# Reordering of weight splits, the block take and the deferred SiLU halves in the ScalarE convolution loop

A Trainium2 kernel in raw Bass, reviewed for correctness before it was run.

## The reference

~~~python
import jax, jax.numpy as jnp
from jax import lax
import numpy as np
D_MODEL = 2048
BATCH = 1
SEQ = 256
DEPTH = 2
D_MIX = D_MODEL
ATT_GROUPS = ((128, 1), (512, 4), (2048, 16))
N_ATT_GROUPS = len(ATT_GROUPS)
ATT_WIDTH = D_MIX // 4
ATT_HEAD_DIM = 64
ATT_HEADS = ATT_WIDTH // ATT_HEAD_DIM
ATT_QKV = N_ATT_GROUPS * ATT_WIDTH
ROT_DIM = ATT_HEAD_DIM // 4
ROPE_THETA = 500000.0
ATT_BLOCK = 128
SGU_WIDTH = D_MIX // 4
SGU_GROUPS = 4
SGU_GROUP_DIM = SGU_WIDTH // SGU_GROUPS
SGU_CHUNK = 128
MLSTM_WIDTH = D_MIX - ATT_WIDTH - SGU_WIDTH
MLSTM_HEADS = 4
MLSTM_HEAD_DIM = MLSTM_WIDTH // MLSTM_HEADS
MLSTM_CHUNK = 128
CONV_WIDTH = 4
LN_EPS = 1e-5
SPLIT_SIZES = (
    ATT_QKV, ATT_QKV, ATT_QKV, ATT_WIDTH,
    SGU_WIDTH, SGU_WIDTH, SGU_WIDTH,
    MLSTM_WIDTH, MLSTM_WIDTH, MLSTM_WIDTH,
    MLSTM_WIDTH, MLSTM_WIDTH,
    MLSTM_HEADS, MLSTM_HEADS,
)
D_IN = sum(SPLIT_SIZES)
kernel_name = 'hybrid_dilated_attn_sgu_mlstm_deepnorm'
F32 = jnp.float32
def split_columns(z):
    idx, acc = [], 0
    for s in SPLIT_SIZES[:-1]:
        acc += s
        idx.append(acc)
    return jnp.split(z, idx, axis=-1)
def layer_norm(x, g, b):
    xf = x.astype(F32)
    mu = xf.mean(-1, keepdims=True)
    var = jnp.square(xf - mu).mean(-1, keepdims=True)
    return ((xf - mu) * lax.rsqrt(var + LN_EPS) * g + b).astype(x.dtype)
def head_norm(h, g):
    B, S, _ = h.shape
    hh = h.reshape(B, S, MLSTM_HEADS, MLSTM_HEAD_DIM)
    mu = hh.mean(-1, keepdims=True)
    var = jnp.square(hh - mu).mean(-1, keepdims=True)
    return ((hh - mu) * lax.rsqrt(var + LN_EPS)).reshape(B, S, MLSTM_WIDTH) * g
def rope_tables(positions):
    half = ROT_DIM // 2
    inv_freq = ROPE_THETA ** (-jnp.arange(half, dtype=F32) * 2.0 / ROT_DIM)
    ang = positions.astype(F32)[..., None] * inv_freq
    return jnp.cos(ang)[:, :, None, :], jnp.sin(ang)[:, :, None, :]
def apply_partial_rope(t, cos, sin):
    half = ROT_DIM // 2
    tr = t[..., :ROT_DIM].astype(F32)
    t1, t2 = tr[..., :half], tr[..., half:]
    rot = jnp.concatenate([t1 * cos - t2 * sin, t2 * cos + t1 * sin], axis=-1)
    return jnp.concatenate([rot.astype(t.dtype), t[..., ROT_DIM:]], axis=-1)
def dilated_window_attention(q, k, v, window, dilation):
    B, S, H, hd = q.shape
    reach = window // dilation
    L = S // dilation
    nb = -(-L // ATT_BLOCK)
    Lp = nb * ATT_BLOCK
    def to_sub(t):
        t = t.astype(F32).reshape(B, L, dilation, H, hd).transpose(0, 2, 3, 1, 4)
        t = jnp.pad(t, ((0, 0), (0, 0), (0, 0), (0, Lp - L), (0, 0)))
        return t.reshape(B, dilation, H, nb, ATT_BLOCK, hd)
    def with_prev(t):
        prev = jnp.pad(t, ((0, 0), (0, 0), (0, 0), (1, 0), (0, 0), (0, 0)))[:, :, :, :-1]
        return jnp.concatenate([prev, t], axis=4)
    qb, kb, vb = to_sub(q), to_sub(k), to_sub(v)
    kw, vw = with_prev(kb), with_prev(vb)
    s = jnp.einsum('bdhnqc,bdhnkc->bdhnqk', qb, kw) * (hd ** -0.5)
    qi = jnp.arange(ATT_BLOCK)[:, None] + ATT_BLOCK
    ki = jnp.arange(2 * ATT_BLOCK)[None, :]
    dist = qi - ki
    band = (dist >= 0) & (dist <= reach)
    blk_ids = jnp.arange(nb)[:, None, None]
    valid = band[None] & ((blk_ids > 0) | (ki >= ATT_BLOCK)[None])
    s = jnp.where(valid, s, -jnp.inf)
    m = s.max(-1, keepdims=True)
    p = jnp.exp(s - m)
    l = p.sum(-1, keepdims=True)
    o = jnp.einsum('bdhnqk,bdhnkc->bdhnqc', p, vw) / l
    lse = (m + jnp.log(l))[..., 0]
    o = o.reshape(B, dilation, H, Lp, hd)[:, :, :, :L].transpose(0, 3, 1, 2, 4).reshape(B, S, H, hd)
    lse = lse.reshape(B, dilation, H, Lp)[..., :L].transpose(0, 3, 1, 2).reshape(B, S, H)
    return o, lse
def spatial_gating(u, v, ln_g, ln_b, w_s, b_s):
    B, S, _ = v.shape
    v = layer_norm(v, ln_g, ln_b)
    nc = S // SGU_CHUNK
    vc = v.reshape(B, nc, SGU_CHUNK, SGU_GROUPS, SGU_GROUP_DIM)
    w = w_s * jnp.tril(jnp.ones((SGU_CHUNK, SGU_CHUNK), dtype=w_s.dtype))
    mixed = jnp.einsum('gts,bcsgk->bctgk', w, vc) + b_s.T[None, None, :, :, None]
    return u * mixed.reshape(B, S, SGU_WIDTH)
def causal_depthwise_conv(x, w, b):
    y = lax.conv_general_dilated(
        x, w[:, None, :], window_strides=(1,), padding=[(CONV_WIDTH - 1, 0)],
        dimension_numbers=('NWC', 'WIO', 'NWC'), feature_group_count=x.shape[-1])
    return y + b
def mlstm_chunkwise(q, k, v, ig, lf):
    B, H, S, d = q.shape
    L = MLSTM_CHUNK
    nc = S // L
    def chunks(t):
        return jnp.moveaxis(t.reshape(B, H, nc, L, *t.shape[3:]), 2, 0)
    xs = (chunks(q), chunks(k), chunks(v), chunks(ig), chunks(lf))
    causal = jnp.tril(jnp.ones((L, L), dtype=bool))
    def step(carry, inp):
        C, n, m = carry
        qc, kc, vc, ic, fc = inp
        b = jnp.cumsum(fc, axis=-1)
        g = b[..., -1]
        D = jnp.where(causal, b[..., :, None] - b[..., None, :] + ic[..., None, :], -jnp.inf)
        m_inter = b + m[..., None]
        m_t = jnp.maximum(D.max(-1), m_inter)
        inter = jnp.exp(m_inter - m_t)
        sc = jnp.einsum('bhtd,bhsd->bhts', qc, kc) * jnp.exp(D - m_t[..., None])
        num = jnp.einsum('bhts,bhsd->bhtd', sc, vc) + inter[..., None] * jnp.einsum('bhtk,bhkv->bhtv', qc, C)
        den = sc.sum(-1) + inter * jnp.einsum('bhtk,bhk->bht', qc, n)
        h = num / jnp.maximum(jnp.abs(den), jnp.exp(-m_t))[..., None]
        a = g[..., None] - b + ic
        m_new = jnp.maximum(g + m, a.max(-1))
        decay = jnp.exp(g + m - m_new)
        wts = jnp.exp(a - m_new[..., None])
        C = decay[..., None, None] * C + jnp.einsum('bhs,bhsk,bhsv->bhkv', wts, kc, vc)
        n = decay[..., None] * n + jnp.einsum('bhs,bhsk->bhk', wts, kc)
        return (C, n, m_new), h
    init = (jnp.zeros((B, H, d, d), F32), jnp.zeros((B, H, d), F32), jnp.full((B, H), -jnp.inf, F32))
    _, hs = lax.scan(step, init, xs)
    return jnp.moveaxis(hs, 0, 2).reshape(B, H, S, d)
def mixer_sublayer(x, cos, sin, w_in, sgu_ln_g, sgu_ln_b, w_spatial, b_spatial,
                   conv_w, conv_b, b_igate, b_fgate, head_norm_g, w_out):
    B, S, _ = x.shape
    (aq, ak, av, ag, su, sv, sg, mq, mk, mv, mo, mg, mi, mf) = split_columns(x @ w_in)
    nh = N_ATT_GROUPS * ATT_HEADS
    aq = apply_partial_rope(aq.reshape(B, S, nh, ATT_HEAD_DIM), cos, sin)
    ak = apply_partial_rope(ak.reshape(B, S, nh, ATT_HEAD_DIM), cos, sin)
    av = av.reshape(B, S, nh, ATT_HEAD_DIM)
    outs, lses = [], []
    for gi, (window, dilation) in enumerate(ATT_GROUPS):
        hs = slice(gi * ATT_HEADS, (gi + 1) * ATT_HEADS)
        o, lse = dilated_window_attention(aq[:, :, hs], ak[:, :, hs], av[:, :, hs], window, dilation)
        outs.append(o)
        lses.append(lse)
    wts = jax.nn.softmax(jnp.stack(lses), axis=0)
    att = jnp.einsum('gbsh,gbshc->bshc', wts, jnp.stack(outs)).reshape(B, S, ATT_WIDTH).astype(x.dtype)
    sgu = spatial_gating(jax.nn.gelu(su, approximate=False), jax.nn.gelu(sv, approximate=False),
                         sgu_ln_g, sgu_ln_b, w_spatial, b_spatial)
    qk = jax.nn.silu(causal_depthwise_conv(jnp.concatenate([mq, mk], axis=-1), conv_w, conv_b))
    mq, mk = jnp.split(qk, 2, axis=-1)
    def heads(t):
        return t.astype(F32).reshape(B, S, MLSTM_HEADS, MLSTM_HEAD_DIM).transpose(0, 2, 1, 3)
    ig = (mi.astype(F32) + b_igate).transpose(0, 2, 1)
    lf = jax.nn.log_sigmoid(mf.astype(F32) + b_fgate).transpose(0, 2, 1)
    h = mlstm_chunkwise(heads(mq), heads(mk) * (MLSTM_HEAD_DIM ** -0.5), heads(mv), ig, lf)
    h = h.transpose(0, 2, 1, 3).reshape(B, S, MLSTM_WIDTH) * jax.nn.sigmoid(mo.astype(F32))
    ml = head_norm(h, head_norm_g).astype(x.dtype)
    mix = jnp.concatenate([att * jax.nn.silu(ag), sgu * jax.nn.silu(sg), ml * jax.nn.silu(mg)], axis=-1)
    return (mix @ w_out).astype(x.dtype)
def setup_inputs(seed: int = 0) -> dict:
    key = jax.random.key(seed)
    ks = jax.random.split(key, 16)
    beta = (8.0 * DEPTH) ** -0.25
    x = jax.random.normal(ks[0], (BATCH, SEQ, D_MODEL), F32)
    positions = jnp.broadcast_to(jnp.arange(SEQ, dtype=jnp.int32)[None, :], (BATCH, SEQ))
    w_in = jax.random.normal(ks[1], (DEPTH, D_MODEL, D_IN), F32) * D_MODEL ** -0.5
    sgu_ln_g = 1.0 + 0.1 * jax.random.normal(ks[2], (DEPTH, SGU_WIDTH), F32)
    sgu_ln_b = 0.1 * jax.random.normal(ks[3], (DEPTH, SGU_WIDTH), F32)
    w_spatial = jax.random.normal(ks[4], (DEPTH, SGU_GROUPS, SGU_CHUNK, SGU_CHUNK), F32) * SGU_CHUNK ** -0.5
    b_spatial = 1.0 + 0.1 * jax.random.normal(ks[5], (DEPTH, SGU_GROUPS, SGU_CHUNK), F32)
    conv_w = jax.random.normal(ks[6], (DEPTH, CONV_WIDTH, 2 * MLSTM_WIDTH), F32) * CONV_WIDTH ** -0.5
    conv_b = 0.01 * jax.random.normal(ks[7], (DEPTH, 2 * MLSTM_WIDTH), F32)
    b_igate = 0.1 * jax.random.normal(ks[8], (DEPTH, MLSTM_HEADS), F32)
    b_fgate = jnp.linspace(3.0, 6.0, MLSTM_HEADS, dtype=F32)[None, :] + 0.1 * jax.random.normal(ks[9], (DEPTH, MLSTM_HEADS), F32)
    head_norm_g = 1.0 + 0.1 * jax.random.normal(ks[10], (DEPTH, MLSTM_WIDTH), F32)
    w_out = jax.random.normal(ks[11], (DEPTH, D_MIX, D_MODEL), F32) * (D_MIX ** -0.5) * beta
    ln_g = 1.0 + 0.1 * jax.random.normal(ks[12], (DEPTH, D_MODEL), F32)
    ln_b = 0.1 * jax.random.normal(ks[13], (DEPTH, D_MODEL), F32)
    return {'x': x, 'positions': positions, 'w_in': w_in, 'sgu_ln_g': sgu_ln_g, 'sgu_ln_b': sgu_ln_b,
            'w_spatial': w_spatial, 'b_spatial': b_spatial, 'conv_w': conv_w, 'conv_b': conv_b,
            'b_igate': b_igate, 'b_fgate': b_fgate, 'head_norm_g': head_norm_g, 'w_out': w_out,
            'ln_g': ln_g, 'ln_b': ln_b}
def reference(x, positions, w_in, sgu_ln_g, sgu_ln_b, w_spatial, b_spatial, conv_w, conv_b,
              b_igate, b_fgate, head_norm_g, w_out, ln_g, ln_b):
    alpha = (2.0 * DEPTH) ** 0.25
    cos, sin = rope_tables(positions)
    for l in range(DEPTH):
        y = mixer_sublayer(x, cos, sin, w_in[l], sgu_ln_g[l], sgu_ln_b[l], w_spatial[l], b_spatial[l],
                           conv_w[l], conv_b[l], b_igate[l], b_fgate[l], head_norm_g[l], w_out[l])
        x = layer_norm(alpha * x + y, ln_g[l], ln_b[l])
    return x
_drawn_inputs = setup_inputs
def setup_inputs(seed=0):
    import zlib
    import numpy as np
    out = dict(_drawn_inputs(seed))
    spreads = {}
    factors = {'sgu_ln_g': 7.908,
     'sgu_ln_b': 8.0,
     'b_spatial': 5.623,
     'conv_b': 8.0,
     'b_igate': 64.0,
     'head_norm_g': 2.72}
    for name, (base, spread) in spreads.items():
        noise = np.random.default_rng([zlib.crc32(name.encode()), seed]).standard_normal(out[name].shape)
        drawn = base * np.exp(spread * noise) if base else spread * noise
        out[name] = __import__('jax').numpy.asarray(drawn.astype(out[name].dtype))
    for name, factor in factors.items():
        out[name] = (out[name] * factor).astype(out[name].dtype)
    return out
~~~

## The kernel before

This version passed the check below.

Parts that the change does not touch are left out, as marked.

~~~python
from contextlib import ExitStack
import concourse.bass as bass
from concourse import mybir
F32, F32R, I32 = mybir.dt.float32, mybir.dt.float32r, mybir.dt.int32
ALU, ACT, AX = mybir.AluOpType, mybir.ActivationFunctionType, mybir.AxisListType
P = 128
DEPTH, SEQ, D = 2, 256, 2048
TT = SEQ // P
KT = D // P
BW = 512
KC = 2
CH = KT // KC
RING = 4
GROUPS, HEADS, HD = 3, 8, 64
DILATION = (1, 4, 16)
WINDOW = (128, 512, 2048)
PAIRS = HEADS // 2
ORDER = (1, 2, 0)
NCOMP = 2
RES = 4
LEN = SEQ // RES
SLOTS = TT * PAIRS
QUADRANTS = ((0, 0), (1, 0), (0, 1), (1, 1))
ROT = 8
ROPE_THETA = 500000.0
MH, MD = 4, 256
SG, SGD = 4, 128
NG = 2 * MH
EPS = 1e-5
ALPHA = (2.0 * DEPTH) ** 0.25
SCALE = HD ** -0.5
MSCALE = MD ** -0.5
NEG = -3.0e38
N_PARAMS = 9
AQ, AK, AV, AG, SU, SV, SGATE, MQ, MK, MV, MO, MG = 0, 3, 6, 9, 10, 11, 12, 13, 15, 17, 19, 21
KH = D // 2
GATE_PIECES = {(0, 1): 2, (0, 2): 2, (1, 0): 2, (1, 1): 2, (1, 2): 2, (2, 0): 2, (2, 1): 2, (2, 2): 2}
N_LOOP = 1
N_SU, N_SV, N_CONV, N_MV, N_MG1, N_SG, N_OUT = 13, 14, 15, 19, 21, 22, 23
NBLK = 27
Q_GATES, Q_SU, Q_SV, Q_CONV, Q_MV, Q_MG1, Q_SG, Q_OUT = 13, 14, 15, 16, 20, 22, 23, 24
QBLK = 28
OUT_ORDER = (0, 1, 4, 5, 6, 7, 2, 3)
XP = D // BW
PIECES = ((0, 1), (1, 1), (0, 0), (1, 0), (2, 1), (2, 0), (3, 1), (3, 0))
UNITS = tuple((c, 1, 2) for c in range(4)) + tuple((c, 0, 1) for c in range(4)) + tuple((c, 0, TT) for c in range(4, CH))
AHEAD = (0, N_LOOP, N_OUT + XP - 1)
# ... lines 48 to 54 left out
def hybrid_layers(nc, x, x_t, positions, w_in, gate_w, w_out, gate_bias, sgu_g, sgu_b, w_spatial, b_spatial,
                  conv_w, conv_b, head_g, ln_g, ln_b, ln_b_t, out):
    with ExitStack() as ctx:
        def sb(name, shape, dt=F32):
            return ctx.enter_context(nc.sbuf_tensor(name, shape, dt))
        def sem(name):
            return ctx.enter_context(nc.semaphore(name))
# ... lines 62 to 70 left out
        with nc.sbuf_tensor("ahead", [P, 2, RING, KC, BW], F32R) as ahead:
# ... lines 72 to 89 left out
        TURNED = (0, 2)
        BY_PE = (1, 3)
# ... lines 92 to 143 left out
        v_dram = nc.dram_tensor("v_dram", (DEPTH, NCOMP, SEQ, BW), F32, kind="Internal").ap()
        o_dram = nc.dram_tensor("o_dram", (DEPTH, SEQ, BW), F32, kind="Internal").ap()
        stat_dram = nc.dram_tensor("stat_dram", (DEPTH, SEQ, 2 * HEADS), F32, kind="Internal").ap()
        gmax_dram = nc.dram_tensor("gmax_dram", (DEPTH, MH, SEQ), F32, kind="Internal").ap()
# ... lines 148 to 159 left out
        ps = [ctx.enter_context(nc.psum_tensor(f"ps{i}", [P, BW], F32)) for i in range(8)]
# ... lines 161 to 608 left out
        def _(act):
            own = Own(act, own_act)
            A = nc.scalar.activation
            act.dma_start(xt_raw[:, 0:KC, :], x_t[:, 0:KC, :]).then_inc(xt_landed[0], 16)
            act.sem_inc(z_act, 1)
            for l in range(DEPTH):
# ... lines 615 to 632 left out
                        A(xT_hi[:, order[u] * KC:(order[u] + 1) * KC, :],
                          ps[4 + u % 4][:].rearrange("p (k t) -> p k t", k=KC), ACT.Copy).then_inc(xt_hi, 1)
                if l == 0:
                    for k in range(KC):
                        act.wait_ge(xt_landed[0], 16)
                        x_hi = A(xT_hi[:, k, :], xt_raw[:, k, :], ACT.Copy)
                        x_hi.then_inc(first_hi, 1) if k == 0 else x_hi.then_inc(xt_hi, 1)
                        act.wait_ge(first_landed[k], 16)
                        f = A(hi_of(0, 0)[:, k], w_raw[:, 0, k], ACT.Copy)
                        f.then_inc(first_hi, 1) if k == 0 else f.then_inc(w_hi_done, 1)
                    for c in range(1, CH):
                        k = slice(c * KC, (c + 1) * KC)
                        act.wait_ge(xt_landed[c], 16)
                        A(xT_hi[:, k, :], xt_raw[:, k, :], ACT.Copy).then_inc(xt_hi, 1)
                        split(0, c, c + 1)
                    act.dma_start(pos_i[:], positions[0].rearrange("(t p) -> p t", p=P),
                                  allow_slow_non_contiguous=True).then_inc(pos_landed, 16)
                    for i in range(XP):
                        c = slice(i * BW, (i + 1) * BW)
                        act.dma_start(xres[:, :, c], x[0, :, c].rearrange("(t p) n -> p t n", p=P)
                                      ).then_inc(x_landed[i], 16)
                else:
                    for c in range(5, CH):
                        split(0, c, c + 1)
                        affine(l, c + 3)
                    affine(l, len(UNITS) - 1)
                split(N_LOOP, 0, RING)
                for g in range(GROUPS):
                    n0, q0 = N_LOOP + g * 4, g * 4 + 1
                    pair, comp = l * PAIRS, l * NCOMP + g
                    qk = l * (GROUPS * 2) + g * 2
                    def take(n, s, dst):
                        act.wait_ge(w_used, used(l, n, -1))
                        src = ps[2 * s][:]
                        if len(dst.shape) == 4:
                            src = src.rearrange("p (q h d) -> p q h d", q=PAIRS, h=2)
                        A(dst, src, ACT.Copy).then_inc(z_act, 1)
                    def moved(which, first, last):
                        act.wait_ge(turned, qk + which + 1)
                        for i in range(first, last):
                            u, f = i // 4, i % 4
                            src = zT[which][u * 32:(u + 1) * 32]
                            dst = (qT, kT)[which][f * 32:(f + 1) * 32]
                            if g < NCOMP:
                                mv_ = A(dst.rearrange("p m (r t u i) -> p u t (m r) i", r=RES, t=TT, u=4)[:, u],
                                        src.rearrange("p (t f q i) -> p f t q i", t=TT, f=4, i=8)[:, f], ACT.Copy)
                            else:
                                mv_ = A(dst.rearrange("p m (t u s) -> p u t m s", t=TT, u=4)[:, u],
                                        src.rearrange("p (t m f s) -> p f t m s", t=TT, m=PAIRS, f=4)[:, f], ACT.Copy)
                        if last == 16:
                            mv_.then_inc(qkT_act, 1)
                    def comp_exponentials():
                        act.wait_ge(comp_masked, comp + 1)
                        e = arena[:, 3072:4096]
                        A(e, e, ACT.Exp, scale=SCALE).then_inc(comp_probs, 1)
                    def comp_probs_moved(first, last):
                        act.wait_ge(comp_turned, comp + 1)
                        for i in range(first, last):
                            u, f = i // 4, i % 4
                            e = A(pTC[f * 32:(f + 1) * 32, :, u * 32:(u + 1) * 32],
                                  zp[u * 32:(u + 1) * 32].rearrange("p (s f i) -> p f s i", s=SLOTS, f=4)[:, f], ACT.Copy)
                        if last == 16:
                            e.then_inc(comp_pT_act, 1)
                    def comp_output_copy(comp):
                        act.wait_ge(comp_pv, comp + 1)
                        A(og[:].rearrange("p j (q h d) -> p (j q) h d", q=PAIRS, h=2)[:, :, 0, :],
                          ps[6][:].rearrange("p (s d) -> p s d", s=SLOTS), ACT.Copy).then_inc(comp_og_act, 1)
                    def exponentials(p):
                        act.wait_ge(masked, pair + p + 1)
                        for h in range(2):
                            for t, cols in ((0, slice(0, P)), (1, slice(P, 3 * P))):
                                e = A(pr[:, p % 2, h, cols], pr[:, p % 2, h, cols], ACT.Exp, scale=SCALE,
                                      bias=nmax[:, t, 2 * p + h:2 * p + h + 1],
                                      accum_out=ssum[:, t, 2 * p + h:2 * p + h + 1])
                        e.then_inc(probs, 1)
                    def prob_copy(p):
                        act.wait_ge(pT_ps, pair + p + 1)
                        A(pT[p % 2][:, 0, :], ps[4 + 2 * (p % 2)][:, 0:3 * P], ACT.Copy).then_inc(pT_act, 1)
                    def output_copy(p):
                        act.wait_ge(pv_done, pair + p + 1)
                        A(og[:, :, 2 * p * HD:(2 * p + 1) * HD],
                          ps[4 + 2 * (p % 2)][:, 3 * P:4 * P].rearrange("p (t c) -> p t c", t=TT), ACT.Copy).then_inc(og_act, 1)
                    if l and g == 1:
                        act.wait_ge(x_full, l * TT)
                    take(n0, 0, store[:, g, 0, :])
                    if g == 0:
                        split(n0, 4, 8)
                    else:
                        split(n0, 4, 7)
                        comp_output_copy(comp - 1)
                        act.wait_ge(mdiff_done, l * GROUPS + g)
                        A(factor[:], mdiff[:], ACT.Exp, scale=SCALE).then_inc(factor_done, 1)
                        split(n0, 7, 8)
                    split(n0 + 1, 0, 4)
                    if l == 0 and g == 0:
                        act.wait_ge(tables, 1)
                        A(sincos[:], ang[:], ACT.Sin).then_inc(tables, 1)
                    take(n0 + 1, 1, z[:, 0, 0, :])
                    split(n0 + 1, 4, 8)
                    for i in range(4):
                        split(n0 + 2, i, i + 1)
                        moved(0, 4 * i, 4 * i + 4)
                    take(n0 + 2, 0, z[:, 1, 0, :])
                    split(n0 + 2, 4, 8)
                    split(n0 + 3, 0, 1)
                    moved(1, 0, 8)
                    split(n0 + 3, 1, 2)
                    moved(1, 8, 16)
                    split(n0 + 3, 2, 3)
                    if g < NCOMP:
                        take(n0 + 3, 1, vS[:, 0])
                        split(n0 + 3, 3, 6)
                        comp_exponentials()
                        split(n0 + 3, 6, 7)
                        for i in range(4):
                            split(*((n0 + 3, 7, 8) if i == 0 else (n0 + 4, i - 1, i)))
                            comp_probs_moved(4 * i, 4 * i + 4)
                        split(n0 + 4, 3, 4)
                        continue
                    take(n0 + 3, 1, vA[:, 0, :])
                    split(n0 + 3, 3, 5)
                    exponentials(0)
                    split(n0 + 3, 5, 6)
                    exponentials(1)
                    prob_copy(0)
                    split(n0 + 3, 6, 8)
                    prob_copy(1)
                    split(n0 + 4, 0, 1)
                    exponentials(2)
                    output_copy(0)
                    exponentials(3)
                    output_copy(1)
                    split(n0 + 4, 1, 2)
                    prob_copy(2)
                    split(n0 + 4, 2, 3)
                    take(N_SU, 0, mix[:, 0, 2 * BW:3 * BW])
                    prob_copy(3)
                    split(n0 + 4, 3, 5)
                    output_copy(2)
                    output_copy(3)
                    act.wait_ge(mdiff_done, l * GROUPS + g + 1)
                    A(factor[:], mdiff[:], ACT.Exp, scale=SCALE).then_inc(factor_done, 1)
                def take(n, s, dst):
                    act.wait_ge(w_used, used(l, n, -1))
                    src = ps[2 * s][:]
                    if len(dst.shape) == 3:
                        src = src.rearrange("p (h d) -> p h d", d=MD)
                    A(dst, src, ACT.Copy).then_inc(z_act, 1)
                act.wait_ge(z_act, taken_act(l, Q_SU - 2))
                act.sem_inc(z_act, 1)
                split(N_SU, 5, 7)
                act.wait_ge(g_dve, l * 2 + 1)
                own(A(gtmp, gtmp, ACT.Exp, scale=-1.0))
                A(gtmp, gtmp, ACT.Ln, bias=one[0:MH, :]).then_inc(g_act, 1)
                split(N_SU, 7, 8)
                split(N_SV, 0, 1)
                act.wait_ge(g_dve, l * 2 + 2)
                act.dma_start(gmax_dram[l], gmax).then_inc(gmax_stored, 16)
                A(gem[:], gm, ACT.Exp, scale=-1.0).then_inc(g_act, 1)
                split(N_SV, 1, 2)
                act.wait_ge(gmax_stored, (l + 1) * 16)
                act.dma_start(gbc, gmax_dram[l].rearrange("h t -> (h t)").partition_broadcast(P).rearrange("p (h t) -> p h t", h=MH)
                              ).then_inc(gbc_landed, 16)
                split(N_SV, 2, 4)
                take(N_SV, 0, su[:, 0, :])
                split(N_SV, 4, 6)
                act.wait_ge(decay_dve, l + 1)
                A(decay[:], decay[:], ACT.Exp, scale=-1.0).then_inc(decay_act, 1)
                split(N_SV, 6, 8)
                split(N_CONV, 0, 4)
                take(N_CONV, 1, sv[:, 0, :])
                act.wait_ge(z_act, taken_act(l, Q_SV))
                act.wait_ge(z_dve, taken_dve(l, Q_SV))
                own(A(sv[:], sv[:], ACT.Gelu))
                A(su[:], su[:], ACT.Gelu).then_inc(gelu_done, 1)
                split(N_CONV, 4, 6)
                act.wait_ge(sv_stats, l + 1)
                A(rstd[:, 0, :, 0], mv[:, :, 0, 1], ACT.Sqrt, bias=eps[:]).then_inc(sv_root, 1)
                split(N_CONV, 6, 8)
                def conv_moved(i, first, last):
                    act.wait_ge(conv_turned, l * len(TURNED) + TURNED.index(i) + 1)
                    for k in range(first, last):
                        u, f = k // 4, k % 4
                        mv_ = A(cR[f * 32:(f + 1) * 32].rearrange("p m (t u s) -> p u t m s", t=TT, u=4)[:, u],
                                cT[u * 32:(u + 1) * 32].rearrange("p (t m f s) -> p f t m s", t=TT, m=PAIRS, f=4)[:, f],
                                ACT.Copy)
                    if last == 16:
                        own(mv_)
                def conv_biased(i, src):
                    for hf in range(2):
                        for t in range(2):
                            m = 4 * i + 2 * hf + t
                            y = A(conv_y[:, hf, t, :], src(hf, t), ACT.Identity,
                                  bias=cb[:, m:m + 1], scale=cw[:, m, 3:4])
                        y.then_inc(conv_bias, 1)
                def conv_silued(i, hf):
                    act.wait_ge(conv_done, l * 8 + 2 * i + hf + 1)
                    A(qkT[:, 4 * i + 2 * hf:4 * i + 2 * hf + 2, :], conv_y[:, hf], ACT.Silu).then_inc(conv_silu, 1)
                for i in range(4):
                    n = N_CONV + 1 + i
                    for hf in range(2):
                        split(n, 2 * hf, 2 * hf + 2)
                        if i - 1 in TURNED:
                            conv_silued(i - 1, hf)
                    take(n, i % 2, z[:, i % 2, 0, :])
                    if i in TURNED:
                        for k in range(4):
                            split(n, 4 + k, 5 + k)
                            conv_moved(i, 4 * k, 4 * k + 4)
                        conv_biased(i, lambda hf, t: cR[:, 2 * hf + t, :])
                    else:
                        split(n, 4, 6)
                        act.wait_ge(conv_ps, l * len(BY_PE) + BY_PE.index(i) + 1)
                        conv_biased(i, lambda hf, t: ps[4 + hf][:, t * SEQ:(t + 1) * SEQ])
                        for hf in range(2):
                            split(n, 6 + hf, 7 + hf)
                            conv_silued(i, hf)
                    if i == 0:
                        A(mix[:, :, 0:BW], store[:, 0], ACT.Silu).then_inc(ag_silu, 1)
                    if i == 1:
                        A(mix[:, :, 2 * BW:3 * BW], mix[:, :, 2 * BW:3 * BW], ACT.Silu).then_inc(mg_silu, 1)
                n = N_MV + 1
                split(n, 0, 4)
                act.wait_ge(mix_att, l + 1)
                take(n, 0, vM[:, 0, 0:2, 0:MD])
                split(n, 4, 8)
                split(N_MG1, 0, 4)
                take(N_MG1, 1, vM[:, 0, 2:4, 0:MD])
                A(store[:, 1:3], store[:, 1:3], ACT.Sigmoid).then_inc(mo_sigmoid, 1)
                split(N_MG1, 4, 8)
                split(N_SG, 0, 2)
                act.wait_ge(h_done, (l + 1) * MH)
                A(rstd[:, 0], mv[:, :, :, 1], ACT.Sqrt, bias=eps[:]).then_inc(h_root, 1)
                split(N_SG, 2, 4)
                act.wait_ge(w_used, used(l, N_SG, -1))
                A(mix[:, 0, 3 * BW:4 * BW], ps[0][:], ACT.Silu).then_inc(z_act, 1)
                act.wait_ge(z_dve, taken_dve(l, Q_MG1))
                A(mix[:, 1, 3 * BW:4 * BW], mix[:, 1, 3 * BW:4 * BW], ACT.Silu).then_inc(mg_silu, 1)
                split(N_SG, 4, 8)
                operand(N_OUT, RING, CH, OUT_ORDER, 0, 2)
                split(N_OUT, 0, 4)
                operand(N_OUT, RING, CH, OUT_ORDER, 2, 4)
                act.wait_ge(w_used, used(l, N_OUT, -1))
                A(mix[:, 0, BW:2 * BW], ps[2][:], ACT.Silu)
                A(mix[:, 1, BW:2 * BW], ps[3][:], ACT.Silu).then_inc(z_act, 1)
                operand(N_OUT, RING, CH, OUT_ORDER, 4, CH)
                for i in range(1, D // BW):
                    split(N_OUT + i, 0, 8)
                A(spare[:], eps[:], ACT.Sqrt)
                def root(i, t):
                    act.wait_ge(ln_stats, l * TT + i + 1)
                    A(rstd[:, 0, t, 0:1], mv[:, t, 0, 1:2], ACT.Sqrt, bias=eps[:]).then_inc(ln_root, 1)
                def scale_piece(p, t):
                    act.wait_ge(ln_rstd, l * TT + (1 if t else 2))
                    act.wait_ge(centred, l * len(PIECES) + PIECES.index((p, t)) + 1)
                    c = xres[:, t, p * BW:(p + 1) * BW]
                    A(c, c, ACT.Copy, scale=rstd[:, 1, t, 0:1]).then_inc(scaled, 1)
                if l == DEPTH - 1:
                    root(0, 1)
                    root(1, 0)
                else:
                    split(0, 0, 1, l + 1)
                    root(0, 1)
                    scale_piece(0, 1)
                    split(0, 1, 2, l + 1)
                    scale_piece(1, 1)
                    affine(l + 1, 0)
                    affine(l + 1, 1)
                    split(0, 2, 4, l + 1)
                    affine(l + 1, 2)
                    affine(l + 1, 3)
                    split(0, 4, 5, l + 1)
                    root(1, 0)
                    scale_piece(0, 0)
                    scale_piece(1, 0)
                    affine(l + 1, 4)
                    affine(l + 1, 5)
                    scale_piece(2, 1)
                    affine(l + 1, 6)
                    affine(l + 1, 7)
                    scale_piece(2, 0)
                    scale_piece(3, 1)
                    scale_piece(3, 0)
        @block.vector
        def _(dve):
            own = Own(dve, own_dve)
            V = nc.vector
            TS, TTn, STT = V.tensor_scalar, V.tensor_tensor, V.scalar_tensor_tensor
            V.memset(eps[:], EPS)
            V.memset(zeros[:], 0.0)
            V.memset(one[:], 1.0)
            V.memset(ones[:], 1.0)
            dve.sem_inc(w_lo_done, RING)
            dve.sem_inc(z_dve, 2)
            dve.sem_inc(og_dve, 1)
            for l in range(DEPTH):
                def split(n, c0, c1, l=l):
                    for c in range(c0, c1):
                        dve.wait_ge(w_hi_done, (l * NBLK + n) * CH + c + 1)
                        TTn(lo_of(n, c), w_raw[:, c % RING], hi_of(n, c).bitcast(F32),
                            ALU.subtract).then_inc(w_lo_done, 1)
                def affine(l, i):
                    if i == 0:
                        dve.wait_ge(lnb_t_landed, 16)
                    c, t0, t1 = UNITS[i]
                    dve.wait_ge(xa_hi, (l - 1) * len(UNITS) + i + 1)
                    for j in range(KC):
                        k, at = c * KC + j, j * (t1 - t0) * P
                        f = STT(xT_lo[:, k, t0 * P:t1 * P], ps[4 + i % 4][:, at:at + (t1 - t0) * P],
                                lnb_t[:, l - 1, k:k + 1], xT_hi[:, k, t0 * P:t1 * P].bitcast(F32),
                                ALU.add, ALU.subtract)
                    f.then_inc(xt_lo, 1)
                def operand(n, c0, first, order, u0=0, u1=CH):
                    for u in range(u0, u1):
                        if u >= c0:
                            split(n, u, u + 1)
                        dve.wait_ge(xt_hi, (l + 1) * CH + u + 1)
                        k = slice(order[u] * KC, (order[u] + 1) * KC)
                        TTn(xT_lo[:, k, :], ps[4 + u % 4][:].rearrange("p (k t) -> p k t", k=KC),
                            xT_hi[:, k, :].bitcast(F32), ALU.subtract).then_inc(xt_lo, 1)
                def take(n, s, dst):
                    dve.wait_ge(w_used, used(l, n, -1))
                    src = ps[2 * s + 1][:]
                    if len(dst.shape) == 4:
                        src = src.rearrange("p (q h d) -> p q h d", q=PAIRS, h=2)
                    if len(dst.shape) == 3:
                        src = src.rearrange("p (h d) -> p h d", d=MD)
                    V.tensor_copy(dst, src).then_inc(z_dve, 1)
                if l == 0:
                    for k in range(KC):
                        if k == 0:
                            dve.wait_ge(first_hi, 1)
                        else:
                            dve.wait_ge(xt_hi, 1)
                        x_lo = TTn(xT_lo[:, k, :], xt_raw[:, k, :], xT_hi[:, k, :].bitcast(F32), ALU.subtract)
                        x_lo.then_inc(first_lo, 1) if k == 0 else x_lo.then_inc(xt_lo, 1)
                        if k == 0:
                            dve.wait_ge(first_hi, 2)
                        else:
                            dve.wait_ge(w_hi_done, 1)
                        f = TTn(lo_of(0, 0)[:, k], w_raw[:, 0, k], hi_of(0, 0)[:, k].bitcast(F32), ALU.subtract)
                        f.then_inc(first_lo, 1) if k == 0 else f.then_inc(w_lo_done, 1)
                    for c in range(1, CH):
                        k = slice(c * KC, (c + 1) * KC)
                        dve.wait_ge(xt_hi, c + 1)
                        TTn(xT_lo[:, k, :], xt_raw[:, k, :], xT_hi[:, k, :].bitcast(F32), ALU.subtract
                            ).then_inc(xt_lo, 1)
                        split(0, c, c + 1)
                else:
                    for c in range(5, CH):
                        affine(l, c + 3)
                        split(0, c, c + 1)
                    affine(l, len(UNITS) - 1)
                split(N_LOOP, 0, RING)
                for g in range(GROUPS):
                    n0, q0 = N_LOOP + g * 4, g * 4 + 1
                    pair, comp = l * PAIRS, l * NCOMP + g
                    qk = l * (GROUPS * 2) + g * 2
                    def turn(which):
                        dve.wait_ge(roped, qk + which + 1)
                        if g == NCOMP:
                            V.transpose(zT[which], z[:, which].rearrange("p t c -> p (t c)")).then_inc(turned, 1)
                            return
                        for t in range(TT):
                            f = V.transpose(zT[which][:, t * BW:(t + 1) * BW].rearrange("p (b r i) -> p b i r", r=RES, i=8),
                                            z[:, which, t].rearrange("p (m f s) -> p f m s", m=PAIRS, f=4))
                        f.then_inc(turned, 1)
                    def comp_maxima():
                        dve.wait_ge(comp_scored, comp + 1)
                        dve.wait_ge(merged, l * GROUPS + g + 1)
                        by_row = prC.rearrange("p s h i -> p (s h) i")
                        top = smax[:].rearrange("p t h -> p (t h)")
                        bias = maskC[:, g, :].unsqueeze(1).to_broadcast([P, SLOTS, LEN])
                        for h in range(2):
                            f = TTn(prC[:, :, h, :], ps[4 + h][:].rearrange("p (s i) -> p s i", s=SLOTS), bias, ALU.add)
                        own(f)
                        own(V.tensor_reduce(top, by_row, AX.X, ALU.max))
                        TTn(rmax_new[:], rmax, smax[:], ALU.max)
                        TTn(by_row, by_row, top.unsqueeze(2).to_broadcast([P, 2 * SLOTS, LEN]), ALU.subtract
                            ).then_inc(comp_masked, 1)
                    def comp_sums():
                        dve.wait_ge(comp_probs, comp + 1)
                        V.tensor_reduce(ssum[:].rearrange("p t h -> p (t h)"),
                                        prC.rearrange("p s h i -> p (s h) i"), AX.X, ALU.add)
                    def comp_probs_turned():
                        dve.wait_ge(comp_probs, comp + 1)
                        V.transpose(zp, arena[:, 3072:4096]).then_inc(comp_turned, 1)
                    def comp_output_copy(comp):
                        dve.wait_ge(comp_pv, comp + 1)
                        V.tensor_copy(og[:].rearrange("p j (q h d) -> p (j q) h d", q=PAIRS, h=2)[:, :, 1, :],
                                      ps[7][:].rearrange("p (s d) -> p s d", s=SLOTS)).then_inc(comp_og_dve, 1)
                    def score_maxima(p):
                        dve.wait_ge(scored, pair + p + 1)
                        if p == 0:
                            dve.wait_ge(mask_set, 1)
                            dve.wait_ge(merged, l * GROUPS + g + 1)
                        carry_dve()
                        for h in range(2):
                            for t, cols in ((0, slice(0, P)), (1, slice(P, 3 * P))):
                                f = V.tensor_tensor_reduce(
                                    pr[:, p % 2, h, cols], ps[4 + 2 * (p % 2) + h][:, cols], mask[:, cols], 1.0, NEG,
                                    ALU.add, ALU.max, smax[:, t, 2 * p + h:2 * p + h + 1])
                        own(f)
                        if p == PAIRS - 1:
                            TTn(rmax_new[:], rmax, smax[:], ALU.max)
                        TS(nmax[:, :, 2 * p:2 * p + 2], smax[:, :, 2 * p:2 * p + 2], -SCALE, None,
                           ALU.mult).then_inc(masked, 1)
                    def prob_copy(p):
                        dve.wait_ge(pT_ps, pair + p + 1)
                        V.tensor_copy(pT[p % 2][:, 1, :], ps[5 + 2 * (p % 2)][:, 0:3 * P]).then_inc(pT_dve, 1)
                    def output_copy(p):
                        dve.wait_ge(pv_done, pair + p + 1)
# ... lines 1045 to 1217 left out
                split(N_CONV, 7, 8)
                def conv_taps(i, hf, src):
                    dve.wait_ge(conv_bias, l * 8 + 2 * i + hf + 1)
                    for j, back in ((2, 1), (1, 2), (0, 3)):
                        for t in range(2):
                            m = 4 * i + 2 * hf + t
                            y = conv_y[:, hf, t, back:SEQ]
                            f = STT(y, src(hf, t, SEQ - back), cw[:, m, j:j + 1], y, ALU.mult, ALU.add)
                        own(f) if j else f.then_inc(conv_done, 1)
                for i in range(4):
                    n = N_CONV + 1 + i
                    split(n, 0, 2)
                    if i - 1 in TURNED:
                        conv_taps(i - 1, 0, lambda hf, t, k: cR[:, 2 * hf + t, 0:k])
                    if i == 1:
                        dve.wait_ge(sgu_ps, l + 1)
# ... lines 1234 to 1239 left out
                    split(n, 2, 4)
                    if i - 1 in TURNED:
                        conv_taps(i - 1, 1, lambda hf, t, k: cR[:, 2 * hf + t, 0:k])
                    take(n, i % 2, z[:, i % 2, 1, :])
                    if i in TURNED:
                        dve.wait_ge(z_act, taken_act(l, Q_CONV + i))
                        dve.wait_ge(z_dve, taken_dve(l, Q_CONV + i))
                        V.transpose(cT, z[:, i % 2].rearrange("p t c -> p (t c)")).then_inc(conv_turned, 1)
                        split(n, 4, 8)
                    else:
                        for hf in range(2):
                            split(n, 4 + 2 * hf, 6 + 2 * hf)
                            conv_taps(i, hf, lambda hf, t, k: ps[4 + hf][:, t * SEQ:t * SEQ + k])
                n = N_MV + 1
                split(n, 0, 4)
# ... lines 1255 to 1392 left out
        def _(pool):
            own = Own(pool, own_pool)
            G = nc.gpsimd
# ... lines 1396 to 1547 left out
def kernel(x, positions, w_in, sgu_ln_g, sgu_ln_b, w_spatial, b_spatial, conv_w, conv_b,
# ... lines 1549 to 1568 left out
    args = [nc.dram_tensor(k, v.shape, mybir.dt.from_np(v.dtype), kind="ExternalInput").ap()
            for k, v in arrays.items()]
    out = nc.dram_tensor("out_dram", (1, SEQ, D), F32, kind="ExternalOutput").ap()
# ... lines 1572 to 1575 left out
~~~

## The change

The ScalarE convolution loop finishes the SiLU of a DVE-turned block while the next weight block is already streaming in. The change spreads the two SiLU halves further apart: the first now follows three weight splits, and the second moves behind the take and the fifth split. VectorE gets more time for its conv taps before ScalarE waits on `conv_done`. The fifth split and the PSUM evacuation are therefore no longer held up by the second half's wait.

~~~diff
--- before.py
+++ after.py
@@ -829,20 +829,23 @@
                     act.wait_ge(conv_done, l * 8 + 2 * i + hf + 1)
                     A(qkT[:, 4 * i + 2 * hf:4 * i + 2 * hf + 2, :], conv_y[:, hf], ACT.Silu).then_inc(conv_silu, 1)
                 for i in range(4):
                     n = N_CONV + 1 + i
-                    for hf in range(2):
-                        split(n, 2 * hf, 2 * hf + 2)
-                        if i - 1 in TURNED:
-                            conv_silued(i - 1, hf)
+                    split(n, 0, 3)
+                    if i - 1 in TURNED:
+                        conv_silued(i - 1, 0)
+                    split(n, 3, 4)
                     take(n, i % 2, z[:, i % 2, 0, :])
                     if i in TURNED:
                         for k in range(4):
                             split(n, 4 + k, 5 + k)
                             conv_moved(i, 4 * k, 4 * k + 4)
                         conv_biased(i, lambda hf, t: cR[:, 2 * hf + t, :])
                     else:
-                        split(n, 4, 6)
+                        split(n, 4, 5)
+                        if i - 1 in TURNED:
+                            conv_silued(i - 1, 1)
+                        split(n, 5, 6)
                         act.wait_ge(conv_ps, l * len(BY_PE) + BY_PE.index(i) + 1)
                         conv_biased(i, lambda hf, t: ps[4 + hf][:, t * SEQ:(t + 1) * SEQ])
                         for hf in range(2):
                             split(n, 6 + hf, 7 + hf)
~~~

## The check

The check is the build for the chip, then a run in the instruction-level simulator with its race detector on. The run must end, and the outputs must be finite and agree with the reference within bounds. The ways it can end:

A. it passes
B. a data race: two accesses to the same memory (SBUF, PSUM or DRAM) that nothing orders, a PSUM bank conflict among them
C. a semaphore race: a wait that different increments can meet, or an increment or clear that is not ordered with a wait and can change what the wait sees
D. deadlock or hang: instructions wait on each other for ever, whether the build finds the cycle, the simulator stops, or the run times out
E. NaN or inf turns up in an output or on the way
F. wrong values: finite, but they differ from the reference by more than the check allows
G. a read of memory that was never written or still holds another tile's data, or an access out of bounds
H. the build refuses the kernel: no space, an operand or instruction that the hardware rules do not allow, or a check of the builder such as low-precision accumulation
I. the chip stops the program with an error

## The review, before the run

**What moves.** Only i = 1 and i = 3 change, since `i - 1 in TURNED` holds only there and `TURNED = (0, 2)`. For i = 0 and 2, `split(n, 0, 3)` plus `split(n, 3, 4)` is the old four splits.
- Old order for odd i: s0 s1 silu0 s2 s3 silu1 take s4 s5.
- New order: s0 s1 s2 silu0 s3 take s4 silu1 s5.

**Coverage and counts.** Each chunk 0..7 is still split exactly once and in ascending order, so the `w_hi_done` thresholds keep their meaning. The second half now sits in the `else` branch. Both i = 1 and i = 3 take that branch, so no SiLU is lost. `conv_silu` still gets 8 increments per layer in the order (0,0),(0,1),(1,0)…(3,1), all from ScalarE. `z_act` gets one increment per take, as before.

**Deadlock.**
- ScalarE's silu0 needs taps(i-1,0). VectorE reaches those after `split(n, 0, 2)`, which needs only hi chunks 0 and 1.
- silu1 needs taps(i-1,1). VectorE reaches those after `split(n, 2, 4)`, and ScalarE has issued chunk 3 before it waits.
- VectorE's `split(n, 4, 6)` needs hi chunk 5, which follows silu1. The taps that silu1 waits for come earlier in VectorE order, so there is no cycle.
- The earlier chunk 4 reuses raw slot 0. That slot's lo subtraction, (n,0), precedes both taps.
- The take waits for `used(l, n, -1)`, the end of the previous block. TensorE would have to need silu(i-1,1) inside that block to close a loop. Its code is not shown, but q alone is of little use to the scores before k (i = 2, 3) exists.

**`conv_y`.** `conv_biased(i)` overwrites both halves. VectorE's tap writes finish before it, because each `conv_silued` waits on `conv_done`, and silu1 is still ahead of `conv_biased` in ScalarE order.

The ScalarE read in silu1 against the ScalarE write in `conv_biased` is now a same-engine write-after-read. Before, the take's `z_act` increment came after silu1, and the wait on `conv_ps` closed a semaphore round trip. Now silu1 follows that increment, so program order alone separates them. One split lies between silu1 and the first bias write, and two half-0 bias writes precede the first write to half 1.

The Trainium skill's page "TensorE: Matmul & The Clock Gate" says ScalarE's queue is strict FIFO. "VectorE: DVE Perf Modes" reports stale data for a same-engine read-after-write. A later write behind an earlier read on one in-order engine is a weaker hazard, so this should hold.

**`z[:, 1, 0, :]`.** The take no longer waits for taps(i-1,1), which come after VectorE's `sgu_ps` block at i = 1.
- At i = 3 the old reader is TensorE's conv of block 1, closed by ScalarE's earlier `conv_ps` wait.
- At i = 1 the attention reader is the VectorE transpose, closed by `turned`.
- A hidden alias of `z` with SGU data would be exposed. However, `su` and `sv` carry separate names, and `w_used` orders the take after all TensorE work up to the end of the previous block.

**`cR`.** VectorE reads it in taps(0,·). `conv_moved(2)` overwrites it, and that is still after silu(0,1)'s `conv_done` wait in trip 1.

**PSUM.** `ps[4]` and `ps[5]` for i = 3 were read by bias(1) and taps(1). ScalarE finishes with both at the end of trip 1, before the i = 3 take. At i = 1 VectorE's own take still follows its SGU evacuation, so a TensorE wait on `z_dve` covers it. The take's source `ps[2]` keeps its `w_used` guard.

**qkT.** Its writes only become later, and visible ordering by `conv_silu` is unchanged. A hidden reader relying on `z_act` to imply silu(i-1,1) would break, but that is unlikely given a dedicated semaphore.

**Numerics, shapes, dtypes.** No operand changes. Nothing new is read before it is written.

**Least trust.** The silu1 to `conv_biased` pair on `conv_y`, which lost its semaphore round trip, and next the earlier take into `z[:, 1, 0, :]`.

A 0.79, B 0.12, C 0.01, D 0.04, E 0.01, F 0.01, G 0.01, H 0.005, I 0.005

Forecast: A

## The result

The version failed with a data race.

~~~text
RaceCondition: Single-core race (core 0)
WRITE(conv_y) without proper synchronization with prior op READ(conv_y) which is Activation instruction #366, but this WRITE is only synchronized with Activation instructions through #364.
Prior Instruction I-8355 : ACT Activation wait:S[conv_done]>=2 out=[dt.float32@arena_set+512:[[8192, 128], [1, 512]]] in=[dt.float32@conv_y_set+512:[[1024, 128], [1, 512]], 0, 1, 0] func=ActivationFunctionType.Silu  update:S[conv_silu]++1
Current Instruction I-8362 : ACT Activation out=[dt.float32@conv_y_set+512:[[1024, 128], [1, 256]]] in=[dt.float32@ps5_set:[[512, 128], [1, 256]], dt.float32@cb_set+6:[[16, 128], [1, 1]], dt.float32@cw_set+27:[[64, 128], [1, 1]], 0] func=ActivationFunctionType.Identity 
~~~

## The repair

A later version passed the same check. Against the failing version:

~~~diff
--- before.py
+++ after.py
@@ -828,29 +828,29 @@
                 def conv_silued(i, hf):
                     act.wait_ge(conv_done, l * 8 + 2 * i + hf + 1)
                     A(qkT[:, 4 * i + 2 * hf:4 * i + 2 * hf + 2, :], conv_y[:, hf], ACT.Silu).then_inc(conv_silu, 1)
                 for i in range(4):
                     n = N_CONV + 1 + i
                     split(n, 0, 3)
                     if i - 1 in TURNED:
                         conv_silued(i - 1, 0)
                     split(n, 3, 4)
+                    if i - 1 in TURNED:
+                        split(n, 4, 5)
+                        conv_silued(i - 1, 1)
                     take(n, i % 2, z[:, i % 2, 0, :])
                     if i in TURNED:
                         for k in range(4):
                             split(n, 4 + k, 5 + k)
                             conv_moved(i, 4 * k, 4 * k + 4)
                         conv_biased(i, lambda hf, t: cR[:, 2 * hf + t, :])
                     else:
-                        split(n, 4, 5)
-                        if i - 1 in TURNED:
-                            conv_silued(i - 1, 1)
-                        split(n, 5, 6)
+                        split(n, 5 if i - 1 in TURNED else 4, 6)
                         act.wait_ge(conv_ps, l * len(BY_PE) + BY_PE.index(i) + 1)
                         conv_biased(i, lambda hf, t: ps[4 + hf][:, t * SEQ:(t + 1) * SEQ])
                         for hf in range(2):
                             split(n, 6 + hf, 7 + hf)
                             conv_silued(i, hf)
                     if i == 0:
                         A(mix[:, :, 0:BW], store[:, 0], ACT.Silu).then_inc(ag_silu, 1)
                     if i == 1:
                         A(mix[:, :, 2 * BW:3 * BW], mix[:, :, 2 * BW:3 * BW], ACT.Silu).then_inc(mg_silu, 1)
~~~

## Which parts matter

Each of these was run through the same check:

- only the part of the repair at lines 837 to 837 (from `take(n, i % 2, z[:, i % 2, 0, :])`) of the failing version: failed with a data race ("RaceCondition: Single-core race (core 0) / WRITE(w_hi) without proper synchronization with prior op READ(w_hi) which is DVE instruction #405, but this WRITE is only synchronized with DVE instructions through #403. / Prior Instruction I-10441 : DVE TensorTensor wait:S[w_hi_done]>=141 out=[dt.float32r@w_lo_set:[[4096, 128], [1, 1024]]] in=[dt.float32@w_raw_set:[[4096, 128], [1, 1024]], dt.float32@w_hi_set:[[4096, 128], [1, 1024]]] op=AluOpType.subtract  update:S[w_lo_done]++1")
- only the part of the repair at lines 844 to 847 (from `split(n, 4, 5)`) of the failing version: deadlocked ("DeadlockException: Deadlock detected! / simulate(): machine quiescent with 44 timeline(s) still parked — deadlock: /   core 0 I-10416: parked on SemWait { wait: SyncWait { sync_type: semaphore, id: 104, ant_name: Some("w_hi_done"), wait_mode: sem_ge_imm, wait_value: Some(144), wait_reg: None }, receive_overhead_ns: 7 }")

## Why

**The pair that raced.** Both accesses are to half 1 of `conv_y`, and both come from ScalarE.

The reader's wait is `conv_done` >= 2. The formula `l * 8 + 2 * i + hf + 1` gives 2 for l = 0, block 0, hf = 1. That is `conv_silued(i - 1, 1)` called in trip i = 1 of layer 0.

The writer takes its bias at `cb_set+6` and its scale at `cw_set+27`. With `m = 4 * i + 2 * hf + t`, m = 6 is i = 1, hf = 1, t = 0, and 6 · 4 + 3 = 27 is `cw[:, m, 3:4]`. It reads `ps5`, which is `ps[4 + hf]`. That is the third write of `conv_biased(1, …)`, in the same trip.

**Why nothing orders them.** In the failing version ScalarE's order in that trip is: the take, `split(n, 4, 5)`, `conv_silued(i - 1, 1)`, `split(n, 5, 6)`, `act.wait_ge(conv_ps, …)`, then the bias writes.

The wait on `conv_ps` is the visible path by which ScalarE could learn that its own earlier work is done. That path goes through TensorE, which needs the taken block and hence `z_act`. The take's `z_act` increment now precedes the SiLU, so the returned signal covers work only up to the take.

The message's numbers fit: covered through #364, read at #366. If the ScalarE split is one instruction, the take is #364, the chunk 4 split #365 and the SiLU #366. The ScalarE split and the TensorE code are left out, so the path through TensorE and that mapping are inferences.

Half 0 was not reported, because `conv_silued(i - 1, 0)` still stands before the take.

**What the repair does.** Calling `conv_silued(i - 1, 1)` above the take instead of below it removes the race. The take's increment then follows the read, and the wait on `conv_ps` covers it again. This restores the relation that the passing earlier version had, so it is a real ordering and not a silenced check.

The lines that move the chunk 4 split do not order `conv_y`. The insertions and deletions together keep each chunk split once and each SiLU issued once. The runs of the parts show that neither half stands alone.

- **Insertion only.** Chunk 4 is split twice and the second SiLU half is issued twice in odd trips. The race reported is on `w_hi`. The DVE reader's threshold 141 = 17 · 8 + 4 + 1 is n = 17, chunk 4, that is, trip i = 1. The message as printed does not show the writing instruction; by the code it is the second ScalarE split, which rewrites the high part while VectorE's subtraction, released by the first, is not ordered before it.
- **Removal only.** Chunk 4 is never split in odd trips. Threshold 144 = 17 · 8 + 8 is chunk 7 of n = 17.
  - VectorE's order in trip i = 1 is `split(n, 6, 8)`, with that wait, and then `conv_taps(1, 1)`.
  - ScalarE's order is `split(n, 7, 8)`, which brings the count to 143, then `conv_silued(1, 1)`, then the splits of the next block.
  - So VectorE waits for an increment that ScalarE would issue only in the next trip. ScalarE waits first for a `conv_done` that VectorE produces only after its own wait.
  - The message prints one of 44 parked timelines and not its engine, so this chain is read from the code.

**Not settled.** Whether the chunk 4 split must move above the take is open. Moving only the SiLU above the take and leaving `split(n, 4, 5)` after it looks sufficient; not run.

## On a chip

Nothing shown settles whether a chip would be harmed. The skill page on VectorE reports stale data for a same-engine read-after-write with no semaphore, including a ScalarE accumulator output used as the next op's scale, but it measures no ScalarE write overtaking an earlier ScalarE read. The engine's strict FIFO order and the split and two half-0 bias writes in between make harm less likely; this rests on the pages and the code, not on a run.

## The review in hindsight

The review named the cause but chose another letter. It wrote that "the wait on `conv_ps` closed a semaphore round trip" before the change, that afterwards "program order alone separates them", and it ranked this pair as least trusted.

The step that went wrong is "A later write behind an earlier read on one in-order engine is a weaker hazard, so this should hold." That weighs the likelihood of damage on silicon. The check includes a race detector, and the review in effect assumed without checking that it accepts program order on one engine.

The visible code argues against that assumption. It guards same-engine pairs explicitly: `own(mv_)` stands between the writes of `cR` and the bias reads, `own(A(gtmp, gtmp, ACT.Exp, scale=-1.0))` precedes the next use of `gtmp`, and VectorE's taps use `own(f) if j`. Those are pairs in which the later instruction reads, but they suggest that queue order alone was not being relied on for them. Having found that the only round trip was lost, the review should have made B the forecast.

No printed run contradicts the rest: the split order, the `w_hi_done` and `conv_silu` counts, and the absence of a deadlock in the changed version. The changed version's run ended with the race in layer 0, so it does not confirm them for the whole kernel.

## What to carry to other kernels

When an instruction moves past a semaphore increment on its own engine, list every later wait that drew its cover from that increment, and check that each overwrite of the moved instruction's operands is still covered. In this run the race detector did not accept program order alone for a write after a read on ScalarE. When a call moves between two places in a loop, recount each chunk: issuing it twice gave a race here, and omitting it gave a deadlock.
